# A change to a kernel

A Trainium2 kernel in Tile. Each change is traced through the code before it is run; then its result is given, and at the end why.

## The inputs

From the reference program:

~~~python
D_MODEL = 1024
BATCH = 1
SEQ = 1024
DEPTH = 1
D_RNN = D_MODEL
RG_HEADS = 4
RG_BLOCK = D_RNN // RG_HEADS
RG_C = 8.0
CONV4_WIDTH = 4
D_CONV = D_MODEL
CONV3_WIDTH = 3
D_FF = ((8 * D_MODEL + 3 * 256 - 1) // (3 * 256)) * 256
PLE_DIM = 256
EPS = 1e-6
IN_SPLITS = (D_RNN, D_RNN, D_CONV, D_CONV, D_CONV, D_MODEL, D_MODEL)
W_IN = sum(IN_SPLITS)
IN_OFFSETS = tuple(int(v) for v in np.cumsum(IN_SPLITS)[:-1])
kernel_name = "hybrid_rglru_shortconv_block"
_drawn_inputs = setup_inputs
def setup_inputs(seed: int = 0) -> dict:
    key = jax.random.key(seed)
    ks = jax.random.split(key, 20)
    def nrm(k, shape, fan_in):
        return jax.random.normal(k, shape, jnp.float32) * (fan_in ** -0.5)
    def gain(k, shape):
        return 1.0 + 0.05 * jax.random.normal(k, shape, jnp.float32)
    def bias(k, shape):
        return 0.02 * jax.random.normal(k, shape, jnp.float32)
    x = jax.random.normal(ks[0], (BATCH, SEQ, D_MODEL), jnp.float32)
    p = jax.random.normal(ks[1], (DEPTH, BATCH, SEQ, PLE_DIM), jnp.float32)
    g_mix = gain(ks[2], (DEPTH, D_MODEL))
    w_in = nrm(ks[3], (DEPTH, D_MODEL, W_IN), D_MODEL)
    conv4_w = nrm(ks[4], (DEPTH, CONV4_WIDTH, D_RNN), CONV4_WIDTH)
    conv4_b = bias(ks[5], (DEPTH, D_RNN))
    w_rg_r = nrm(ks[6], (DEPTH, RG_HEADS, RG_BLOCK, RG_BLOCK), RG_BLOCK)
    b_rg_r = bias(ks[7], (DEPTH, RG_HEADS, RG_BLOCK))
    w_rg_i = nrm(ks[8], (DEPTH, RG_HEADS, RG_BLOCK, RG_BLOCK), RG_BLOCK)
    b_rg_i = bias(ks[9], (DEPTH, RG_HEADS, RG_BLOCK))
    a_c = jax.random.uniform(ks[10], (DEPTH, D_RNN), jnp.float32, minval=0.9, maxval=0.999)
    a0 = a_c ** (1.0 / RG_C)
    lru_lambda = jnp.log(a0) - jnp.log1p(-a0)
    conv3_w = nrm(ks[11], (DEPTH, CONV3_WIDTH, D_CONV), CONV3_WIDTH)
    w_out = nrm(ks[12], (DEPTH, D_MODEL, D_MODEL), D_MODEL)
    g_ffn = gain(ks[13], (DEPTH, D_MODEL))
    w_gate_up = nrm(ks[14], (DEPTH, D_MODEL, 2 * D_FF), D_MODEL)
    w_down = nrm(ks[15], (DEPTH, D_FF, D_MODEL), D_FF)
    g_ple = gain(ks[16], (DEPTH, D_MODEL))
    w_ple_gate = nrm(ks[17], (DEPTH, D_MODEL, D_MODEL), D_MODEL)
    w_ple = nrm(ks[18], (DEPTH, PLE_DIM, D_MODEL), PLE_DIM)
    g_final = gain(ks[19], (D_MODEL,))
    return {"x": x, "p": p, "g_mix": g_mix, "w_in": w_in, "conv4_w": conv4_w,
            "conv4_b": conv4_b, "w_rg_r": w_rg_r, "b_rg_r": b_rg_r, "w_rg_i": w_rg_i,
            "b_rg_i": b_rg_i, "lru_lambda": lru_lambda, "conv3_w": conv3_w, "w_out": w_out,
            "g_ffn": g_ffn, "w_gate_up": w_gate_up, "w_down": w_down, "g_ple": g_ple,
            "w_ple_gate": w_ple_gate, "w_ple": w_ple, "g_final": g_final}
def setup_inputs(seed=0):
    import zlib
    import numpy as np
    out = dict(_drawn_inputs(seed))
    spreads = {}
    factors = {'b_rg_r': 62.554, 'b_rg_i': 38.711, 'g_ple': 7.587}
    for name, (base, spread) in spreads.items():
        noise = np.random.default_rng([zlib.crc32(name.encode()), seed]).standard_normal(out[name].shape)
        drawn = base * np.exp(spread * noise) if base else spread * noise
        out[name] = __import__('jax').numpy.asarray(drawn.astype(out[name].dtype))
    for name, factor in factors.items():
        out[name] = (out[name] * factor).astype(out[name].dtype)
    return out
~~~

## The kernel

This version passes the check below.

~~~python
from contextlib import ExitStack, nullcontext
import numpy as np
import concourse.bass as bass
import concourse.tile as tile
from concourse import mybir
from concourse.masks import make_identity
from concourse._compat import with_exitstack
F32 = mybir.dt.float32
F32R = mybir.dt.float32r
BF16 = mybir.dt.bfloat16
AF = mybir.ActivationFunctionType
ALU = mybir.AluOpType
P = 128
T = 1024
D = 1024
H = 512
DFF = 2816
NF = DFF // P
EPS = 1e-6
LEAD = 4
C_W4, C_B4, C_BR, C_BI, C_LAM, C_W3, C_GM, C_GF, C_GP, NCST = 0, 32, 40, 48, 56, 64, 88, 96, 104, 112
RX, RY, CB, CC, CX, GR, GC = range(7)
SECTION_ORDER = (RX, CC, CX, CB, GC, GR, RY)
PAIRS = [(h, s) for h in range(4) for s in SECTION_ORDER]
@with_exitstack
def kernel_body(ctx, tc, x, pT, w_in, w_gu, w_rg, w_out, w_down, w_pg, w_ple, cst, g_fin, out):
    nc = tc.nc
    def pool(st, name, bufs):
        return st.enter_context(tc.tile_pool(name=name, bufs=bufs, reuse_waits="tile"))
    cp = ctx.enter_context(tc.tile_pool(name="cp", bufs=1))
    ops = ctx.enter_context(tc.tile_pool(name="ops", bufs=7))
    sm = ctx.enter_context(tc.tile_pool(name="sm", bufs=2))
    pp = ctx.enter_context(tc.tile_pool(name="pp", bufs=8, space=bass.MemoryType.PSUM))
    m_d = tc.dram_tile([D, T], F32, name="m_d")
    act_d = tc.dram_tile([DFF, T], F32, name="act_d")
    x2_d = tc.dram_tile([T, D], F32, name="x2_d")
    x3_d = tc.dram_tile([T, D], F32, name="x3_d")
    pe_d = tc.dram_tile([T, D], F32, name="pe_d")
    def bank(name):
        return pp.tile([P, H], F32, tag="ps", name=name)
    def sooner(n):
        return tc.high_priority(offset=n) if n else nullcontext()
    ident = cp.tile([P, P], F32, name="ident")
    make_identity(nc, ident)
    cs = cp.tile([P, NCST], F32, name="cs")
    negc = cp.tile([P, 8], F32, name="negc")
    posc = cp.tile([P, 8], F32, name="posc")
    def col(c):
        return cs[:, c:c + 1]
    def split(hi, lo, src):
        nc.scalar.copy(hi, src)
        nc.vector.tensor_sub(lo, src, hi.bitcast(F32))
    def op_of(pieces, name):
        t = ops.tile([P, 2, 4, H], F32R, tag="op", name=name)
        k = 0
        for q in pieces:
            n = q.shape[1]
            split(t[:, 0, k:k + n], t[:, 1, k:k + n], q)
            k += n
        return t
    def each(fn, out, a, b):
        for o, i, j in zip(out, a, b):
            fn(o, i, j)
        return out
    add, sub = nc.vector.tensor_add, nc.vector.tensor_sub
    def halves(t, nk=4):
        return [t[:, 0:2], t[:, 2:nk]]
    def mm(ps, lhs, rhs, first, last, start):
        for n, (i, j) in enumerate(((1, 0), (0, 1), (0, 0))):
            nc.tensor.matmul(ps, lhs(i), rhs(j), start=start and first and n == 0,
                             stop=last and n == 2, skip_group_check=not start)
    def squares(ss, n, piece, jp):
        junk = jp.tile([P, D], BF16, tag="junk", name="junk", bufs=1)
        nc.scalar.activation(junk[:, :piece.shape[1]], piece, AF.Square, accum_out=ss[:, n:n + 1])
    def rstd(ss, nb):
        parts = ss.shape[1] // nb
        v = sm.tile([P, nb], F32, name="rv")
        if parts == 2:
            add(v, ss[:, 0:nb], ss[:, nb:2 * nb])
            ss = v
        nc.vector.tensor_scalar(out=v, in0=ss, scalar1=1.0 / D, scalar2=EPS, op0=ALU.mult, op1=ALU.add)
        s = sm.tile([P, nb], F32, name="rs")
        nc.scalar.sqrt(s, v)
        y = sm.tile([P, nb], F32, name="ry")
        nc.vector.reciprocal(y, s)
        t = sm.tile([P, nb], F32, name="rt")
        nc.vector.tensor_mul(t, y, y)
        nc.vector.tensor_mul(t, t, v)
        nc.vector.tensor_scalar(out=t, in0=t, scalar1=-0.5, scalar2=1.5, op0=ALU.mult, op1=ALU.add)
        z = sm.tile([P, nb], F32, name="rz")
        nc.vector.tensor_mul(z, y, t)
        return z
    def norm_half(xt, ss, gc, piece, spread):
        y = rstd(ss, 4)
        for b in range(4):
            if spread:
                nc.vector.tensor_scalar_mul(xt[b], xt[b], y[:, b:b + 1])
            else:
                nc.scalar.activation(xt[b], xt[b], AF.Copy, scale=y[:, b:b + 1])
        quarters = []
        for kh in range(2):
            q = [piece(), piece()]
            for k in range(4):
                kk = 4 * kh + k
                ps = bank("tp")
                for b in range(4):
                    nc.tensor.transpose(ps[:, b * P:(b + 1) * P], xt[b][:, kk * P:(kk + 1) * P], ident)
                dst = q[k // 2][:, k % 2]
                if spread and k % 2:
                    nc.vector.tensor_scalar_mul(dst, ps, col(gc + kk))
                else:
                    nc.scalar.activation(dst, ps, AF.Copy, scale=col(gc + kk))
            quarters.append(q)
        return quarters
    def right_operands(r11, r21, half1):
        o = [op_of(r11, "b11"), op_of(r21, "b21")]
        r12, r22 = half1()
        o.append(op_of(each(sub, r11, r12, r11), "t1"))
        o.append(op_of(each(sub, r11, r22, r11), "t2"))
        o.append(op_of(r22, "b22"))
        o.append(op_of(each(sub, r12, r22, r12), "t3"))
        o.append(op_of(each(sub, r21, r21, r11), "t4"))
        return o
    def stream(st, srcs, hops, take, pump=lambda: None, ahead=4, early=0):
        wp, wr, ev, ws, wq = st
        made = [0]
        n_pairs = len(srcs)
        seq = []
        for q in range(min(LEAD, n_pairs)):
            seq += [(q, 1), (q, 2)]
        for q in range(n_pairs):
            nxt = [(q + 1, i) for i in (1, 2)] if LEAD <= q + 1 < n_pairs else []
            main = [(q, 5), (q, 6), (q, 3), (q, 7)]
            if q and seq[-1] == (q - 1, 4) and q < LEAD:
                seq[-1:] = [main[0], (q - 1, 4)]
                main = main[1:]
            seq += main + nxt[:1] + [(q, 4)] + nxt[1:]
        raws, dma = {}, [None]
        def raw(q, blk):
            if (q, blk) not in raws:
                t = wr.tile([P, 8, P], F32, tag="wr", name="raw")
                dma[0] = nc.sync.dma_start(out=t, in_=srcs[q][blk])
                raws[q, blk] = t[:, 0:4], t[:, 4:8]
            return raws[q, blk]
        def tmp(fn, a, b, name):
            t = ws.tile([P, 4, P], F32, tag="ws", name=name)
            fn(t, a, b)
            return t
        sums = {}
        def left(q, i):
            if i == 1:
                s = raw(q, 0)[0]
            elif i == 2:
                s = raw(q, 0)[1]
                if q < LEAD:
                    del raws[q, 0]
            elif i == 5:
                (a11, a12), (a21, a22) = raw(q, 0), raw(q, 1)
                s = tmp(add, a21, a22, "s1")
                sums[q, 6] = tmp(sub, s, a11, "s2")
            elif i == 6:
                s = sums[q, 6]
                (a11, a12), (a21, a22) = raw(q, 0), raw(q, 1)
                sums[q, 3] = tmp(sub, a12, s, "s4")
            elif i == 3:
                s = sums[q, 3]
            elif i == 7:
                s = tmp(sub, raw(q, 0)[0], raw(q, 1)[0], "s3")
            else:
                s = raw(q, 1)[1]
            made[0] += 1
            t = (wq if made[0] % 7 == 0 else wp).tile([P, 2, 4, P], F32R, tag="wop", name="wop")
            split(t[:, 0], t[:, 1], s)
            return t
        def keep(ps, name):
            t = ev.tile([P, H], F32, tag="ev", name=name)
            with tc.high_priority(offset=400):
                nc.scalar.copy(t, ps)
            return t
        order = (1, 2, 5, 6, 3, 7, 4)
        queue = []
        for i in range(ahead):
            with tc.high_priority(offset=150):
                queue.append(left(*seq[i]))
        X, Y, s1, p5, u2 = {}, {}, {}, {}, {}
        for n, (q, i) in enumerate(seq):
            w = queue.pop(0)
            if n + ahead < len(seq):
                with sooner(150 if n + ahead < 2 * LEAD else 0):
                    queue.append(left(*seq[n + ahead]))
            if i == 1:
                ps = X[q] = bank("X")
            elif i == 2:
                ps = bank("Z")
            elif i == 5:
                ps = Y[q] = bank("Y")
            else:
                ps = (Y if i == 3 else X)[q]
            r = hops[order.index(i)]
            with sooner(150 if n < early else 0):
                for k in range(4):
                    mm(ps, lambda s: w[:, s, k, :], lambda s: r[:, s, k, :], k == 0, k == 3, i in (1, 2, 5))
            if i == 1:
                s1[q] = keep(ps, "s1")
            elif i == 2:
                take(q)(0, 0, ps, s1.pop(q))
            elif i == 5:
                p5[q] = keep(ps, "p5")
            elif i == 6:
                u2[q] = keep(ps, "u2")
            elif i == 3:
                take(q)(0, 1, ps, u2.pop(q))
            elif i == 7:
                take(q)(1, 1, ps, p5.pop(q))
            else:
                take(q)(1, 0, ps, None)
            pump()
        return dma[0].ins
    def outer(a, b, s1, nk, acc, after=lambda i: None, mid=lambda: None):
        def prep(i):
            if i == 1:
                return op_of(a[0, 0], "a11"), op_of(b[0, 0], "b11")
            if i == 2:
                return op_of(a[0, 1], "a12"), op_of(b[1, 0], "b21")
            if i == 5:
                each(add, s1, a[1, 0], a[1, 1])
                each(sub, b[0, 0], b[0, 1], b[0, 0])
                return op_of(s1, "s1"), op_of(b[0, 0], "t1")
            if i == 6:
                each(sub, a[1, 0], a[0, 0], a[1, 0])
                each(sub, a[0, 0], s1, a[0, 0])
                each(sub, b[0, 0], b[1, 1], b[0, 0])
                return op_of(a[0, 0], "s2"), op_of(b[0, 0], "t2")
            if i == 3:
                each(sub, a[0, 1], a[0, 1], a[0, 0])
                return op_of(a[0, 1], "s4"), op_of(b[1, 1], "b22")
            if i == 7:
                each(sub, b[0, 1], b[1, 1], b[0, 1])
                return op_of(a[1, 0], "s3"), op_of(b[0, 1], "t3")
            each(sub, b[1, 0], b[1, 0], b[0, 0])
            return op_of(a[1, 1], "a22"), op_of(b[1, 0], "t4")
        order = (1, 2, 5, 6, 3, 7, 4)
        gives = {1: (0, 0), 2: (0, 0), 5: (1, 1), 6: (0, 1), 3: (0, 1), 7: (1, 1), 4: (1, 0)}
        queue = [prep(1), prep(2)]
        X = [bank("X") for _ in range(4)]
        Y = None
        for n, i in enumerate(order):
            ao, bo = queue.pop(0)
            if 0 < n < 5:
                queue.append(prep(order[n + 2]))
            if i == 2:
                banks = [bank("Z") for _ in range(4)]
            elif i == 5:
                banks = Y = [bank("Y") for _ in range(4)]
            else:
                banks = Y if i == 3 else X
            for tb in range(4):
                for k in range(nk):
                    mm(banks[tb], lambda s: ao[:, s, k, tb * P:(tb + 1) * P], lambda s: bo[:, s, k, :],
                       k == 0, k == nk - 1, i in (1, 2, 5))
                with tc.high_priority(offset=100):
                    acc(gives[i][0] * 4 + tb, gives[i][1], banks[tb])
            after(i)
            if i == 1:
                mid()
                queue.append(prep(5))
    def load(pieces, src, r0, c0):
        for q in pieces:
            n = q.shape[1]
            nc.sync.dma_start(out=q, in_=src[r0:r0 + n * P, c0:c0 + H].rearrange("(k p) t -> p k t", p=P))
            r0 += n * P
    class Frame:
        def __init__(self, st, name, nq):
            self.pq = pool(st, name + "q", nq)
            self.pb = pool(st, name + "b", 4)
            self.pa = pool(st, name + "a", 4)
            self.pr = pool(st, name + "r", 4)
            self.pj = pool(st, name + "j", 1)
        def q(self, name, nk=4):
            return halves(self.pq.tile([P, 4, H], F32, tag="q", name=name), nk)
        def xs(self, name="xt"):
            return [(self.pa if b < 4 else self.pb).tile([P, D], F32, tag="x", name=name) for b in range(8)]
        def r(self):
            return self.pr.tile([P, 2, H], F32, tag="r", name="r")
        def r_late(self):
            return self.pa.tile([P, 2, H], F32, tag="x", name="r_late")
    def x_pieces():
        for half, dh in ((0, 0), (1, 1), (0, 1), (1, 0)):
            for b in range(4 * half, 4 * half + 4):
                yield b, dh
    def load_x(src, xt, part=None):
        for b, dh in x_pieces():
            nc.sync.dma_start(out=xt[b][:, dh * H:(dh + 1) * H], in_=src[b * P:(b + 1) * P, dh * H:(dh + 1) * H])
    def stats():
        return [sm.tile([P, 8], F32, name="ss") for _ in range(2)]
    def residual(xt, ss, fr, last, store):
        def acc(b, dh, ps):
            piece = xt[b][:, dh * H:(dh + 1) * H]
            add(piece, ps, piece)
        def after(i):
            if not last:
                return
            half, dh = {3: (0, 1), 7: (1, 1), 4: (1, 0)}.get(i, (None, None))
            if half is None:
                return
            if i == 3:
                for b in range(4):
                    squares(ss[0], b, xt[b][:, 0:H], fr.pj)
                    nc.sync.dma_start(out=store[b * P:(b + 1) * P, 0:H], in_=xt[b][:, 0:H])
            for b in range(4 * half, 4 * half + 4):
                piece = xt[b][:, dh * H:(dh + 1) * H]
                squares(ss[half], 4 * dh + b % 4, piece, fr.pj)
                nc.sync.dma_start(out=store[b * P:(b + 1) * P, dh * H:(dh + 1) * H], in_=piece)
        return acc, after
    def stream_pools(st):
        wr = pool(st, "wr", 4)
        wp, ev, ws = pool(st, "wp", 6), pool(st, "ev", 3), pool(st, "ws", 3)
        return wp, wr, ev, ws, pool(st, "wq", 1)
    with ExitStack() as st:
        fr = Frame(st, "p0", 5)
        warm = sm.tile([P, 1], F32, name="warm", bufs=1)
        nc.vector.memset(warm, 1.0)
        nc.scalar.sqrt(warm, warm)
        prow, wple = fr.q("prow"), fr.q("wple")
        pl, wl = (ops.tile([P, 2, 4, H], F32R, tag="op", name=n) for n in ("o_p", "o_wple"))
        for h in range(2):
            for t, o, src in ((prow, pl, pT), (wple, wl, w_ple)):
                nc.sync.dma_start(out=t[h], in_=src[:, h * H:(h + 1) * H].rearrange("(k p) t -> p k t", p=P))
                split(o[:, 0, 2 * h:2 * h + 2], o[:, 1, 2 * h:2 * h + 2], t[h])
        xt = fr.xs()
        for b in range(8):
            nc.sync.dma_start(out=xt[b], in_=x[b * P:(b + 1) * P, :])
            if b == 0:
                nc.sync.dma_start(out=cs, in_=cst)
        ss = stats()
        def ple(dh):
            for tb in range(8):
                ps = bank("ple")
                c = (tb % 4) * P
                for k in range(2):
                    mm(ps, lambda s: pl[:, s, 2 * (tb // 4) + k, c:c + P], lambda s: wl[:, s, 2 * dh + k, :],
                       k == 0, k == 1, True)
                t = fr.pj.tile([P, H], F32, tag="peo", name="peo", bufs=2)
                nc.scalar.copy(t, ps)
                nc.sync.dma_start(out=pe_d[tb * P:(tb + 1) * P, dh * H:(dh + 1) * H], in_=t)
        ple(0)
        for b in range(4):
            squares(ss[0], b, xt[b], fr.pj)
        r11, r21 = norm_half(xt[0:4], ss[0][:, 0:4], C_GM, fr.r, True)
        ple(1)
        def half1():
            for b in range(4):
                squares(ss[1], b, xt[4 + b], fr.pj)
            return norm_half(xt[4:8], ss[1][:, 0:4], C_GM, fr.r_late, True)
        hops = right_operands(r11, r21, half1)
    with ExitStack() as st:
        sp = stream_pools(st)
        wp, wr = sp[:2]
        zp = pool(st, "zp", 12)
        tp = pool(st, "tp", 6)
        store = {}
        def ztile(name):
            return zp.tile([P, H + 4], F32, tag="z", name=name)
        def ttile(name):
            return tp.tile([P, H], F32, tag="t", name=name)
        def gathered(dst, psum, sb):
            with tc.high_priority(offset=400):
                if sb is None:
                    nc.scalar.copy(dst, psum)
                else:
                    add(dst, psum, sb)
        def halo(sec, h, blk, width):
            a, b = store[sec, h, blk, 0], store[sec, h, blk, 1]
            nc.vector.memset(a[:, 4 - width:4], 0.0)
            nc.vector.tensor_copy(b[:, 4 - width:4], a[:, H + 4 - width:H + 4])
        def both(sec, h, blk):
            return (sec, h, blk, 0) in store and (sec, h, blk, 1) in store
        def recurrence(h):
            prev = [None, None]
            for half in range(2):
                xc = []
                for blk in range(2):
                    c = 2 * h + blk
                    xr = store.pop((RX, h, blk, half))
                    t = ttile("xc")
                    nc.scalar.activation(t, xr[:, 4:H + 4], AF.Identity, scale=col(C_W4 + 24 + c), bias=col(C_B4 + c))
                    for k in (2, 1, 0):
                        nc.vector.scalar_tensor_tensor(out=t, in0=xr[:, k + 1:k + 1 + H], scalar=col(C_W4 + 8 * k + c),
                                                       in1=t, op0=ALU.mult, op1=ALU.add)
                    xc.append(t)
                    yield
                xo = []
                for blk in range(2):
                    t = wp.tile([P, 2, H], F32R, tag="wop", name="xo")
                    split(t[:, 0], t[:, 1], xc[blk])
                    xo.append(t)
                raw = wr.tile([P, 2, 2, 256], F32, tag="wr", name="rg_raw")
                nc.sync.dma_start(out=raw, in_=w_rg[h])
                gates = {}
                for g, b in ((0, C_BR), (1, C_BI)):
                    rw = wp.tile([P, 2, 2, 256], F32R, tag="wop", name="rg_w")
                    split(rw[:, 0], rw[:, 1], raw[:, g])
                    for blk in range(2):
                        ps = bank("rg")
                        for it in range(2):
                            mm(ps, lambda s: rw[:, s, it, blk * P:(blk + 1) * P], lambda s: xo[it][:, s],
                               it == 0, it == 1, True)
                        t = ttile("gate")
                        nc.scalar.activation(t, ps, AF.Sigmoid, bias=col(b + 2 * h + blk))
                        gates[blk, g] = t
                    yield
                for blk in range(2):
                    nc.vector.tensor_mul(xc[blk], xc[blk], gates[blk, 1])
                yield
                a = []
                for blk in range(2):
                    c = 2 * h + blk
                    r = gates[blk, 0]
                    t = ttile("a")
                    nc.scalar.activation(t, r, AF.Exp, scale=negc[:, c:c + 1])
                    nc.scalar.activation(r, r, AF.Tanh, scale=posc[:, c:c + 1])
                    a.append(t)
                for blk in range(2):
                    t = bank("m2")
                    r = gates[blk, 0]
                    nc.scalar.activation(t, a[blk], AF.Square)
                    nc.vector.scalar_tensor_tensor(out=r, in0=t, scalar=1.0, in1=r, op0=ALU.add, op1=ALU.mult)
                yield
                for blk in range(2):
                    nc.scalar.sqrt(gates[blk, 0], gates[blk, 0])
                for blk in range(2):
                    nc.vector.tensor_mul(xc[blk], xc[blk], gates[blk, 0])
                    hs = ztile("hs")[:, 0:H]
                    nc.vector.tensor_tensor_scan(out=hs, data0=a[blk], data1=xc[blk],
                                                 initial=0.0 if half == 0 else prev[blk][:, H - 1:H],
                                                 op0=ALU.mult, op1=ALU.add)
                    prev[blk] = hs
                    store["h", h, blk, half] = hs
                yield
        lam = cs[:, C_LAM:C_LAM + 8]
        def tiny(name):
            return sm.tile([P, 8], F32, name=name, bufs=1)
        neg, e, s, q, w = tiny("neg"), tiny("e"), tiny("s"), tiny("q"), tiny("w")
        nc.vector.tensor_scalar_mul(neg, lam, -1.0)
        nc.vector.tensor_tensor(out=w, in0=neg, in1=lam, op=ALU.max)
        nc.scalar.activation(e, w, AF.Exp, scale=-1.0)
        nc.vector.tensor_scalar_add(q, e, 2.0)
        nc.vector.reciprocal(q, q)
        nc.vector.tensor_mul(s, e, q)
        nc.vector.tensor_mul(q, s, s)
        nc.vector.memset(w, 1.0 / 19)
        for n in (17, 15, 13, 11, 9, 7, 5, 3, 1):
            nc.vector.tensor_mul(w, w, q)
            nc.vector.tensor_scalar_add(w, w, 1.0 / n)
        nc.vector.tensor_mul(w, w, s)
        nc.vector.tensor_scalar_mul(w, w, 2.0)
        nc.vector.tensor_scalar_max(neg, neg, 0.0)
        nc.vector.tensor_add(w, w, neg)
        nc.vector.tensor_scalar_mul(posc, w, 8.0)
        nc.vector.tensor_scalar_mul(negc, w, -8.0)
        work = []
        count = [0]
        def pump():
            count[0] += 1
            if count[0] % 2 == 0 and work and next(work[0], False) is False:
                work.pop(0)
        def need(key):
            while key not in store:
                next(work[0])
            return store[key]
        def gate_v(h, blk, half):
            key = h, blk, half
            if ("v", *key) not in store:
                return
            v = store["v", *key]
            for sec in (CB, GC):
                if (sec, *key) in store:
                    nc.vector.tensor_mul(v, v, store.pop((sec, *key)))
        def taker(h, sec):
            def take(blk, half, psum, sb):
                key = (h, blk, half)
                if sec in (RX, CC):
                    t = store[sec, *key] = ztile("z")
                    gathered(t[:, 4:H + 4], psum, sb)
                    if sec == RX and both(RX, h, blk):
                        halo(RX, h, blk, 3)
                        if both(RX, h, 1 - blk):
                            work.append(recurrence(h))
                    return
                t = ztile("z")[:, 0:H]
                fn = {RY: AF.Gelu_apprx_tanh, GR: AF.Sigmoid, GC: AF.Sigmoid}.get(sec)
                if fn is not None and sb is None:
                    nc.scalar.activation(t, psum, fn)
                else:
                    gathered(t, psum, sb)
                    if fn is not None:
                        nc.scalar.activation(t, t, fn)
                if sec == CX:
                    c = store.pop((CC, *key))
                    nc.vector.tensor_mul(c[:, 4:H + 4], c[:, 4:H + 4], t)
                    store[CX, *key] = c
                    if both(CX, h, blk):
                        halo(CX, h, blk, 2)
                        cc = 2 * h + blk
                        for hf in range(2):
                            s = store.pop((CX, h, blk, hf))
                            v = ztile("v")[:, 0:H]
                            nc.scalar.activation(v, s[:, 4:H + 4], AF.Copy, scale=col(C_W3 + 16 + cc))
                            for k in (1, 0):
                                nc.vector.scalar_tensor_tensor(out=v, in0=s[:, k + 2:k + 2 + H],
                                                               scalar=col(C_W3 + 8 * k + cc), in1=v,
                                                               op0=ALU.mult, op1=ALU.add)
                            store["v", h, blk, hf] = v
                            gate_v(h, blk, hf)
                elif sec in (CB, GC):
                    store[sec, *key] = t
                    gate_v(*key)
                elif sec == GR:
                    hs = need(("h", *key))
                    g = store["g", *key] = t
                    nc.vector.tensor_mul(g, g, hs)
                else:
                    v = store.pop(("v", *key))
                    nc.vector.tensor_mul(t, t, store.pop(("g", *key)))
                    add(v, v, t)
                    r0 = (2 * h + blk) * P
                    nc.sync.dma_start(out=m_d[r0:r0 + P, half * H:(half + 1) * H], in_=v)
            return take
        loaded = stream(sp, [w_in[s * 4 + h] for h, s in PAIRS], hops, lambda n: taker(*PAIRS[n]), pump=pump, early=1)
    def raw_pair(name):
        t = ops.tile([P, 2, 4, H], F32, tag="op", name=name)
        return t
    with ExitStack() as st:
        fr = Frame(st, "p2", 5)
        r1 = raw_pair("a11b11")
        a = {(0, 0): halves(r1[:, 0])}
        b = {(0, 0): halves(r1[:, 1])}
        with tc.issue_after(loaded):
            load(a[0, 0], m_d, 0, 0)
            load(b[0, 0], w_out, 0, 0)
        a[0, 1], b[1, 0] = fr.q("a12"), fr.q("b21")
        load(a[0, 1], m_d, H, 0)
        load(b[1, 0], w_out, H, 0)
        xt = fr.xs()
        bc = raw_pair("bc")
        b[0, 1], b[1, 1] = halves(bc[:, 0]), halves(bc[:, 1])
        with tc.issue_after(loaded):
            load(b[0, 1], w_out, 0, H)
        a[1, 0], a[1, 1] = fr.q("a21"), fr.q("a22")
        load(a[1, 0], m_d, 0, H)
        load(a[1, 1], m_d, H, H)
        load_x(x, xt)
        load(b[1, 1], w_out, H, H)
        ss = stats()
        acc, after = residual(xt, ss, fr, True, x2_d)
        q_r = []
        def after2(i):
            after(i)
            if i == 3:
                q_r.extend(norm_half(xt[0:4], ss[0], C_GF, fr.r, False))
        outer(a, b, fr.q("s1"), 4, acc, after2)
        hops = right_operands(*q_r, lambda: norm_half(xt[4:8], ss[1], C_GF, fr.r_late, True))
    with ExitStack() as st:
        sp = stream_pools(st)
        ap = pool(st, "ap", 10)
        held = {}
        def swiglu(f):
            def take(blk, half, psum, sb):
                t = psum
                if sb is not None:
                    t = ap.tile([P, H], F32, tag="a", name="a")
                    with tc.high_priority(offset=400):
                        add(t, psum, sb)
                if blk == 0:
                    nc.scalar.activation(t, t, AF.Silu)
                    held[f, half] = t
                else:
                    r = held.pop((f, half))
                    nc.vector.tensor_mul(r, t, r)
                    nc.sync.dma_start(out=act_d[f * P:(f + 1) * P, half * H:(half + 1) * H], in_=r)
            return take
        loaded = stream(sp, [w_gu[f] for f in range(NF)], hops, swiglu, early=3)
    with ExitStack() as st:
        fr = Frame(st, "p4", 5)
        chunks = ((0, 3), (6, 4), (14, 4))
        r1 = raw_pair("a11b11")
        qs = [fr.q(n) for n in ("a12", "b21", "a21", "a22", "s1")]
        bc = raw_pair("bc")
        xt = fr.xs()
        ss = stats()
        q_r = []
        for n, (f0, nk) in enumerate(chunks):
            k = [[q[0], q[1][:, 0:nk - 2]] for q in qs]
            a = {(0, 0): halves(r1[:, 0], nk), (0, 1): k[0], (1, 0): k[2], (1, 1): k[3]}
            b = {(0, 0): halves(r1[:, 1], nk), (1, 0): k[1], (0, 1): halves(bc[:, 0], nk), (1, 1): halves(bc[:, 1], nk)}
            r0, rh = f0 * P, nk * P
            with tc.issue_after(loaded):
                load(a[0, 0], act_d, r0, 0)
                load(b[0, 0], w_down, r0, 0)
            load(a[0, 1], act_d, r0 + rh, 0)
            load(b[1, 0], w_down, r0 + rh, 0)
            with tc.issue_after(loaded):
                load(b[0, 1], w_down, r0, H)
            load(a[1, 0], act_d, r0, H)
            load(a[1, 1], act_d, r0 + rh, H)
            if n == 0:
                load_x(x2_d, xt)
            load(b[1, 1], w_down, r0 + rh, H)
            acc, after = residual(xt, ss, fr, n == 2, x3_d)
            def after4(i):
                after(i)
                if n == 2 and i == 3:
                    q_r.extend(norm_half(xt[0:4], ss[0], C_GP, fr.r, False))
            outer(a, b, k[4], nk, acc, after4)
        raws = {(j, dh): fr.q("b") for dh in range(2) for j in range(2)}
        right = {}
        for dh in range(2):
            for j in range(2):
                load(raws[j, dh], w_pg, j * H, dh * H)
        def op_b(dh):
            for j in range(2):
                right[j, dh] = op_of(raws[j, dh], "b")
        def op_in_x(pieces, name):
            t = [[fr.pa.tile([P, 2, H], F32R, tag="x", name=name) for _ in range(2)] for _ in range(2)]
            for n, q in enumerate(pieces):
                split(t[0][n], t[1][n], q)
            return lambda s, k: t[s][k // 2][:, k % 2]
        def op_a(quarters):
            o = [op_of(quarters[0], "a")]
            return [lambda s, k: o[0][:, s, k], op_in_x(quarters[1], "a")]
        gf = fr.pj.tile([P, D], F32, tag="gf", name="gf")
        nc.sync.dma_start(out=gf, in_=g_fin)
        fin, fss = {}, {}
        def gate(b, dh, left):
            ps = bank("pg")
            c = (b % 4) * P
            for n, (i, j) in enumerate(((1, 0), (0, 1), (0, 0))):
                for k in range(8):
                    nc.tensor.matmul(ps, left[k // 4](i, k % 4)[:, c:c + P], right[k // 4, dh][:, j, k % 4, :],
                                     start=n + k == 0, stop=n == 2 and k == 7)
            if b not in fin:
                t = fin[b] = fr.pq.tile([P, 2, D], F32, tag="q", name="fin")
                nc.sync.dma_start(out=t[:, 0], in_=x3_d[b * P:(b + 1) * P, :])
                nc.sync.dma_start(out=t[:, 1], in_=pe_d[b * P:(b + 1) * P, :])
                fss[b] = sm.tile([P, 2], F32, name="fss", bufs=4)
            cols = slice(dh * H, (dh + 1) * H)
            xr, pr = fin[b][:, 0, cols], fin[b][:, 1, cols]
            nc.scalar.activation(ps, ps, AF.Sigmoid)
            nc.vector.tensor_mul(pr, ps, pr)
            add(xr, xr, pr)
            squares(fss[b], dh, xr, fr.pj)
            if dh == 0:
                return
            y = rstd(fss[b], 1)
            xr = fin[b][:, 0]
            nc.vector.scalar_tensor_tensor(out=xr, in0=xr, scalar=y, in1=gf, op0=ALU.mult, op1=ALU.mult)
            nc.sync.dma_start(out=out[b * P:(b + 1) * P, :], in_=xr)
        left0 = op_a(q_r)
        op_b(0)
        for b in range(2):
            gate(b, 0, left0)
        op_b(1)
        late = [p for n in ("r12", "r22") for p in fr.q(n)]
        q_late = norm_half(xt[4:8], ss[1], C_GP, lambda: late.pop(0), True)
        for b in range(2, 4):
            gate(b, 0, left0)
        left1 = [op_of(q_late[0], "a"), op_of(q_late[1], "a")]
        left1 = [lambda s, k, o=o: o[:, s, k] for o in left1]
        for b in range(4):
            gate(b, 1, left0)
        for b in range(4, 8):
            for dh in range(2):
                gate(b, dh, left1)
def _columns(a):
    a = np.asarray(a).reshape(-1, 8, P)
    return a.transpose(2, 0, 1).reshape(P, -1)
def _pair_rows(w):
    n = w.shape[1]
    return np.ascontiguousarray(w.reshape(8, P, n, 2, P).transpose(2, 3, 1, 0, 4))
def _arrays(x, p, g_mix, w_in, conv4_w, conv4_b, w_rg_r, b_rg_r, w_rg_i, b_rg_i, lru_lambda, conv3_w, w_out,
            g_ffn, w_gate_up, w_down, g_ple, w_ple_gate, w_ple, g_final):
    c = np.ascontiguousarray
    n = lambda a: np.asarray(a)
    gu = n(w_gate_up)[0].reshape(D, 2, NF, P).transpose(0, 2, 1, 3)
    rg = np.stack([n(w_rg_r)[0], n(w_rg_i)[0]])
    return {
        "x": c(n(x)[0]),
        "pT": c(n(p)[0, 0].T),
        "w_in": _pair_rows(n(w_in)[0].reshape(D, 28, 2, P)),
        "w_gu": _pair_rows(gu),
        "w_rg": c(rg.reshape(2, 4, 2, P, 256).transpose(1, 3, 0, 2, 4)),
        "w_out": c(n(w_out)[0]),
        "w_down": c(n(w_down)[0]),
        "w_pg": c(n(w_ple_gate)[0]),
        "w_ple": c(n(w_ple)[0]),
        "cst": c(np.concatenate([_columns(n(a)[0]) for a in (conv4_w, conv4_b, b_rg_r, b_rg_i, lru_lambda, conv3_w,
                                                              g_mix, g_ffn, g_ple)], axis=1)),
        "g_fin": c(np.broadcast_to(n(g_final), (P, D))),
    }
def build(nc, arrays):
    args = [nc.dram_tensor(f"in_{k}", a.shape, mybir.dt.from_np(a.dtype), kind="ExternalInput").ap()
            for k, a in arrays.items()]
    out = nc.dram_tensor("out_0", (T, D), F32, kind="ExternalOutput").ap()
    with tile.TileContext(nc) as tc:
        kernel_body(tc, *args, out)
def kernel(**inputs):
    import concourse.bacc as bacc
    from concourse.bass_utils import run_bass_kernel_spmd as run
    arrays = _arrays(**inputs)
    nc = bacc.Bacc("TRN2", target_bir_lowering=False, num_devices=1)
    build(nc, arrays)
    r = run(nc, [{f"in_{k}": a for k, a in arrays.items()}], core_ids=[0])
    return r.results[0]["out_0"].reshape(1, T, D)
~~~

## The check

Each version is built for the chip and then run in the instruction-level simulator with its race detector on. The run must end, and the outputs must be finite and agree with the reference within bounds. A version can fail by a data race, a semaphore race, a deadlock, NaN or inf, wrong values, a read of memory that it has not written, or a refusal by the build. The simulator fills memory that was never written with NaN and refuses most reads of bytes that still belong to an earlier tile. Tile gives a tile its slot at its first write; tiles of one tag take their slots in the order in which the code first writes them, while other ready work may be reordered; a deadlock over slots is found when the kernel is built.

## Change 1, to the kernel above

~~~diff
--- before.py
+++ after.py
@@ -124,6 +124,7 @@
     def stream(st, srcs, hops, take, pump=lambda: None, ahead=4, early=0):
         wp, wr, ev, ws, wq = st
         made = [0]
+        made_of = [0, 0, 0]
         n_pairs = len(srcs)
         seq = []
         for q in range(min(LEAD, n_pairs)):
@@ -147,7 +148,7 @@
             fn(t, a, b)
             return t
         sums = {}
-        def left(q, i):
+        def source(q, i):
             if i == 1:
                 s = raw(q, 0)[0]
             elif i == 2:
@@ -168,26 +169,36 @@
                 s = tmp(sub, raw(q, 0)[0], raw(q, 1)[0], "s3")
             else:
                 s = raw(q, 1)[1]
+            return (s,)
+        def high(s):
             made[0] += 1
             t = (wq if made[0] % 7 == 0 else wp).tile([P, 2, 4, P], F32R, tag="wop", name="wop")
-            split(t[:, 0], t[:, 1], s)
+            nc.scalar.copy(t[:, 0], s)
+            return t, s
+        def low(t, s):
+            sub(t[:, 1], s, t[:, 0].bitcast(F32))
             return t
+        steps = [(source, ahead + 2), (high, ahead + 1), (low, ahead)]
+        ready = [list(seq), [], [], []]
+        def advance(n):
+            for j, (fn, lead) in enumerate(steps):
+                k = made_of[j]
+                while k < min(n + lead, len(seq)):
+                    with sooner(150 if k < 2 * LEAD else 0):
+                        ready[j + 1].append(fn(*ready[j][k]))
+                    k += 1
+                made_of[j] = k
         def keep(ps, name):
             t = ev.tile([P, H], F32, tag="ev", name=name)
             with tc.high_priority(offset=400):
                 nc.scalar.copy(t, ps)
             return t
         order = (1, 2, 5, 6, 3, 7, 4)
-        queue = []
-        for i in range(ahead):
-            with tc.high_priority(offset=150):
-                queue.append(left(*seq[i]))
+        advance(0)
         X, Y, s1, p5, u2 = {}, {}, {}, {}, {}
         for n, (q, i) in enumerate(seq):
-            w = queue.pop(0)
-            if n + ahead < len(seq):
-                with sooner(150 if n + ahead < 2 * LEAD else 0):
-                    queue.append(left(*seq[n + ahead]))
+            w = ready[3][n]
+            advance(n + 1)
             if i == 1:
                 ps = X[q] = bank("X")
             elif i == 2:
@@ -378,56 +389,69 @@
         def recurrence(h):
             prev = [None, None]
             for half in range(2):
-                xc = []
+                xc, xo, gates, a = [], [], {}, []
                 for blk in range(2):
                     c = 2 * h + blk
-                    xr = store.pop((RX, h, blk, half))
                     t = ttile("xc")
-                    nc.scalar.activation(t, xr[:, 4:H + 4], AF.Identity, scale=col(C_W4 + 24 + c), bias=col(C_B4 + c))
+                    nc.scalar.activation(t, store[RX, h, blk, half][:, 4:H + 4], AF.Identity,
+                                         scale=col(C_W4 + 24 + c), bias=col(C_B4 + c))
+                    xc.append(t)
+                raw = wr.tile([P, 2, 2, 256], F32, tag="wr", name="rg_raw")
+                nc.sync.dma_start(out=raw, in_=w_rg[h])
+                yield
+                for blk in range(2):
+                    c = 2 * h + blk
+                    xr, t = store.pop((RX, h, blk, half)), xc[blk]
                     for k in (2, 1, 0):
                         nc.vector.scalar_tensor_tensor(out=t, in0=xr[:, k + 1:k + 1 + H], scalar=col(C_W4 + 8 * k + c),
                                                        in1=t, op0=ALU.mult, op1=ALU.add)
-                    xc.append(t)
                     yield
-                xo = []
                 for blk in range(2):
                     t = wp.tile([P, 2, H], F32R, tag="wop", name="xo")
-                    split(t[:, 0], t[:, 1], xc[blk])
+                    nc.scalar.copy(t[:, 0], xc[blk])
                     xo.append(t)
-                raw = wr.tile([P, 2, 2, 256], F32, tag="wr", name="rg_raw")
-                nc.sync.dma_start(out=raw, in_=w_rg[h])
-                gates = {}
-                for g, b in ((0, C_BR), (1, C_BI)):
-                    rw = wp.tile([P, 2, 2, 256], F32R, tag="wop", name="rg_w")
-                    split(rw[:, 0], rw[:, 1], raw[:, g])
+                yield
+                rw = wp.tile([P, 2, 2, 256], F32R, tag="wop", name="rg_w")
+                nc.scalar.copy(rw[:, 0], raw[:, 0])
+                for blk in range(2):
+                    sub(xo[blk][:, 1], xc[blk], xo[blk][:, 0].bitcast(F32))
+                yield
+                sub(rw[:, 1], raw[:, 0], rw[:, 0].bitcast(F32))
+                yield
+                for g, bias in ((0, C_BR), (1, C_BI)):
                     for blk in range(2):
                         ps = bank("rg")
                         for it in range(2):
                             mm(ps, lambda s: rw[:, s, it, blk * P:(blk + 1) * P], lambda s: xo[it][:, s],
                                it == 0, it == 1, True)
-                        t = ttile("gate")
-                        nc.scalar.activation(t, ps, AF.Sigmoid, bias=col(b + 2 * h + blk))
-                        gates[blk, g] = t
+                        t = gates[blk, g] = ttile("gate")
+                        nc.scalar.activation(t, ps, AF.Sigmoid, bias=col(bias + 2 * h + blk))
+                    if g == 0:
+                        rw = wp.tile([P, 2, 2, 256], F32R, tag="wop", name="rg_w")
+                        nc.scalar.copy(rw[:, 0], raw[:, 1])
+                        yield
+                        sub(rw[:, 1], raw[:, 1], rw[:, 0].bitcast(F32))
                     yield
                 for blk in range(2):
                     nc.vector.tensor_mul(xc[blk], xc[blk], gates[blk, 1])
-                yield
-                a = []
-                for blk in range(2):
                     c = 2 * h + blk
                     r = gates[blk, 0]
                     t = ttile("a")
                     nc.scalar.activation(t, r, AF.Exp, scale=negc[:, c:c + 1])
                     nc.scalar.activation(r, r, AF.Tanh, scale=posc[:, c:c + 1])
                     a.append(t)
-                for blk in range(2):
-                    t = bank("m2")
+                squared = [bank("m2"), bank("m2")]
+                for blk in range(2):
+                    nc.scalar.activation(squared[blk], a[blk], AF.Square)
+                yield
+                for blk in range(2):
                     r = gates[blk, 0]
-                    nc.scalar.activation(t, a[blk], AF.Square)
-                    nc.vector.scalar_tensor_tensor(out=r, in0=t, scalar=1.0, in1=r, op0=ALU.add, op1=ALU.mult)
+                    nc.vector.scalar_tensor_tensor(out=r, in0=squared[blk], scalar=1.0, in1=r,
+                                                   op0=ALU.add, op1=ALU.mult)
                 yield
                 for blk in range(2):
                     nc.scalar.sqrt(gates[blk, 0], gates[blk, 0])
+                yield
                 for blk in range(2):
                     nc.vector.tensor_mul(xc[blk], xc[blk], gates[blk, 0])
                     hs = ztile("hs")[:, 0:H]
@@ -458,11 +482,16 @@
         nc.vector.tensor_add(w, w, neg)
         nc.vector.tensor_scalar_mul(posc, w, 8.0)
         nc.vector.tensor_scalar_mul(negc, w, -8.0)
-        work = []
-        count = [0]
+        work, due, count = [], [], [0]
+        def later(n, fn):
+            due.append((count[0] + n, fn))
         def pump():
             count[0] += 1
-            if count[0] % 2 == 0 and work and next(work[0], False) is False:
+            now = [fn for n, fn in due if n <= count[0]]
+            due[:] = [(n, fn) for n, fn in due if n > count[0]]
+            for fn in now:
+                fn()
+            if work and next(work[0], False) is False:
                 work.pop(0)
         def need(key):
             while key not in store:
@@ -494,31 +523,25 @@
                 else:
                     gathered(t, psum, sb)
                     if fn is not None:
-                        nc.scalar.activation(t, t, fn)
+                        later(1, lambda: nc.scalar.activation(t, t, fn))
+                later(2 if fn is not None else 1, lambda: use(t, *key))
+            def use(t, *key):
+                h, blk, half = key
                 if sec == CX:
                     c = store.pop((CC, *key))
                     nc.vector.tensor_mul(c[:, 4:H + 4], c[:, 4:H + 4], t)
                     store[CX, *key] = c
                     if both(CX, h, blk):
                         halo(CX, h, blk, 2)
-                        cc = 2 * h + blk
-                        for hf in range(2):
-                            s = store.pop((CX, h, blk, hf))
-                            v = ztile("v")[:, 0:H]
-                            nc.scalar.activation(v, s[:, 4:H + 4], AF.Copy, scale=col(C_W3 + 16 + cc))
-                            for k in (1, 0):
-                                nc.vector.scalar_tensor_tensor(out=v, in0=s[:, k + 2:k + 2 + H],
-                                                               scalar=col(C_W3 + 8 * k + cc), in1=v,
-                                                               op0=ALU.mult, op1=ALU.add)
-                            store["v", h, blk, hf] = v
-                            gate_v(h, blk, hf)
+                        later(1, lambda: conv3(h, blk, 0))
+                        later(2, lambda: conv3(h, blk, 1))
                 elif sec in (CB, GC):
                     store[sec, *key] = t
                     gate_v(*key)
                 elif sec == GR:
                     hs = need(("h", *key))
-                    g = store["g", *key] = t
-                    nc.vector.tensor_mul(g, g, hs)
+                    store["g", *key] = t
+                    nc.vector.tensor_mul(t, t, hs)
                 else:
                     v = store.pop(("v", *key))
                     nc.vector.tensor_mul(t, t, store.pop(("g", *key)))
@@ -526,7 +549,21 @@
                     r0 = (2 * h + blk) * P
                     nc.sync.dma_start(out=m_d[r0:r0 + P, half * H:(half + 1) * H], in_=v)
             return take
+        def conv3(h, blk, half):
+            c = 2 * h + blk
+            s = store.pop((CX, h, blk, half))
+            v = ztile("v")[:, 0:H]
+            nc.scalar.activation(v, s[:, 4:H + 4], AF.Copy, scale=col(C_W3 + 16 + c))
+            def rest():
+                for k in (1, 0):
+                    nc.vector.scalar_tensor_tensor(out=v, in0=s[:, k + 2:k + 2 + H], scalar=col(C_W3 + 8 * k + c),
+                                                   in1=v, op0=ALU.mult, op1=ALU.add)
+                store["v", h, blk, half] = v
+                gate_v(h, blk, half)
+            later(1, rest)
         loaded = stream(sp, [w_in[s * 4 + h] for h, s in PAIRS], hops, lambda n: taker(*PAIRS[n]), pump=pump, early=1)
+        while due or work:
+            pump()
     def raw_pair(name):
         t = ops.tile([P, 2, 4, H], F32, tag="op", name=name)
         return t
~~~

### Trace

1. The diff, in order.
 - `stream`: `left` becomes `source`, `high` and `low`, run by `advance` with leads 6, 5 and 4. Tags `wr` (4 slots), `ws` (3), `wop` (6 in `wp`, 1 in `wq`).
 - `recurrence`: more yields, an earlier `rg_raw`, and xo and rw split over several yields. Tags `wop`, `wr`, `t` (6), `ps` (8), `z` (12).
 - `pump`: every hop, with a `due` list through `later`.
 - `taker`: post-processing moves into `use`; the convolution moves into `conv3` and `rest`.
 - After the stream: `while due or work: pump()`.

2. `advance`: does `ready[3][n]` exist when it is read? `advance(0)` makes sources 0..5, highs 0..4, lows 0..3. Hop n reads `ready[3][n]`, then `advance(n + 1)` carries lows to n+4. Tuples fit: `(q, i)` into `source`, `(s,)` into `high`, `(t, s)` into `low`. `min(..., len(seq))` stops the tail. The high and low halves of `wop` are both written before the matmul, with the formula of `split`. Closed.

3. The order of `seq`. Indices 0..7 are blocks 1 and 2 of q=0..3; 8..11 are 5,6,3,7 of q=0; 12 is 5 of q=1, 13 is 4 of q=0. Index 27 is 1 of q=4, then 4 of q=3, 2 of q=4, and from there 5,6,3,7,1',4,2' repeats. `made[0] % 7 == 0` picks 6, 13, 20, 27, 34; from 27 on this is block 1, but for the stream's last tile, so block 1 sits in `wq`.

4. Can `ws` jam? Sources 8, 9 and 11 write s1 and s2, s4, s3. s3 needs s1's slot, freed by high and low of index 8. Source 12 writes the next s1 and s2, needing lows 9 and 10. Low 10 is coded just after source 12, but it waits on no `ws` tile; its `wop` tile was first written earlier. No cycle.

5. Can `wr` jam, now that `rg_raw` is held from yield 1 to the second `sub` of raw? At source 5' of a steady pair, (q,0) is freed by `s3`, and (q,1), (q+1,0), `rg_raw`, (q+1,1) make four. The lead: recurrence(0) is appended at hop 13 and takes `rg_raw` in that pump; source 22 then needs (3,0) and (3,1) beside (2,1) and `rg_raw`, four again, with (2,0) freed by source 21 and (1,1) by low 18. Source 27 waits only for low 23. The release of `rg_raw` is never required.

6. Can `wop` deadlock through PSUM order? The two xo tiles live until the second gate's matmuls, and banks are first written in code order. Let rw0 be written in pump n0, when highs reach n0+5. The g=0 banks and rw1 come in pump n0+2 (highs to n0+7), the g=1 banks in pump n0+3.
 For rw0, only tiles n0+3..n0+5 can be stuck behind the g=0 banks: at most three, plus two xo, five of six.
 For rw1, rw0 is releasable, since its matmuls need hops up to n0+2 only. Stuck tiles lie in n0+4..n0+7. In the window 1',4,2',5', 4 accumulates into an existing bank and can run, 1' is in `wq`, so 2' and 5' remain. The window 4,2',5',6' has two, as X' already exists; 2',5',6',3' has three. Three plus two xo is five, leaving one slot.
 For recurrence(0) itself, n0 is 17; tiles 20..24 hold only index 22 as a new bank. The second half has n0 = 30; 34 (`wq`), 36 and 37 are stuck. Slots remain.

7. `t` tag: xc0, xc1 and four gates fill six. `a` for blk 0 comes after `tensor_mul(xc[0], xc[0], gates[0, 1])`, which frees gates[0,1]; blk 1 likewise. The next half's xc waits for the scan, which needs a `z` slot, counted next.

8. `z` tag. A half has 13 yields, so hs of (0, blk, 0) is allocated in pump 25. Still held then: the two second-half RX tiles and four v (`conv3` for blk 0 in pumps 21 and 22, for blk 1 in 24 and 25, each before the work step). The c tiles are freed by their own `rest`. Six plus two hs is eight of twelve. At the first v: four c, two RX, one CB, one CX, eight. In GR: four v, four hs, one or two new, ten. RX of the next head overlaps only the last delayed RY `use`, whose frees need no new `z` tile.

9. `ps` tag: two m2 banks are now live together. Beside them X, Y, X' and Z give six; in the lead the X banks of q=2 and 3 and a Y are live at the gates. The m2 banks are freed by the `scalar_tensor_tensor`, which needs only r and them. One PSUM input and an SBUF r in that instruction is legal by the Trainium skill's PSUM page, which allows VectorE at most one tensor from PSUM.

10. Does `later` let a reader run before its writer is coded? A `take` at hop n sees count n, so `later(1)` runs in that same hop's pump and `later(2)` in the next. The sigmoid therefore precedes `use`. In `use`, CX pops CC, gathered at once by an earlier hop (CC at 3, CX at 5 for (0,0)). `halo` runs once both halves are stored, before `conv3`, and `rest` one pump after its ACT write. `gate_v` is called both from `rest` and from CB and GC, so either order applies both factors. Closures bind `t`, `fn`, `key` of one call, and `h, blk, half` are local to `use`.

11. GR: key (0,0,0) is used in pump 37, hs exists since 25; (0,0,1) is taken at hop 39, hs from yield 26 in pump 38. `need` finds its key without stepping an ended generator. RY comes a section later, so `"g"` and the gated `"v"` are stored. `next(work[0], False)` returns None at a yield, so only an ended generator is popped. The drain loop ends and runs inside the pools' `ExitStack`, so every `m_d` store is coded before the next phase reads it.

12. Values in `recurrence`: the first conv tap reads `store[...]`, the later ones the popped same tile. `rw` is reassigned only after the g=0 matmuls are coded, and `raw[:, 1]` fills both halves before g=1. The renamed `bias` indexes C_BR then C_BI. Formulas are unchanged.

13. Weighing: the riskiest new access is the first write of the second `rg_w` with xo held and highs a hop further ahead. It closes because block 1 falls in `wq`, leaving at most three stuck tiles beside two xo. Names, order, values and the other tags close too. The forecast is a pass, with slot order as the remaining risk.

Verdict before the run: it passes the check (chance of passing: 85 in 100).

### Result

The version passed the check.

## Why change 1 passed

A near version deadlocked:

~~~text
DeadlockException: Deadlock detected!
Tile raw_2252 (needed by I-2253, InstDMACopy from kernel.py::143) is waiting for a slot of tag 'wr' of pool 'wr' (bufs=4); all of that tag's slots are held by raw_1949, raw_2062, raw_2141, rg_raw_2019.
Tile rg_w_2081 (needed by I-2082, InstTensorCopy from kernel.py::51) is waiting for a slot of tag 'wop' of pool 'wp' (bufs=6); all of that tag's slots are held by wop_1955, wop_1979, wop_2044, wop_2064, xo_2013, xo_2016.
Tile s3_2224 (needed by I-2225, InstTensorTensor from kernel.py::148) is waiting for a slot of tag 'ws' of pool 'ws' (bufs=3); all of that tag's slots are held by s1_2143, s2_2145, s4_2164.
[cut]
~~~

From that version to this one (the hunks that bear on the fault; 5 others are left out):

~~~diff
--- before.py
+++ after.py
@@ -390,26 +390,34 @@
             prev = [None, None]
             for half in range(2):
-                xc = []
+                xc, xo, gates, a = [], [], {}, []
                 for blk in range(2):
                     c = 2 * h + blk
-                    xr = store.pop((RX, h, blk, half))
                     t = ttile("xc")
-                    nc.scalar.activation(t, xr[:, 4:H + 4], AF.Identity, scale=col(C_W4 + 24 + c), bias=col(C_B4 + c))
+                    nc.scalar.activation(t, store[RX, h, blk, half][:, 4:H + 4], AF.Identity,
+                                         scale=col(C_W4 + 24 + c), bias=col(C_B4 + c))
+                    xc.append(t)
+                raw = wr.tile([P, 2, 2, 256], F32, tag="wr", name="rg_raw")
+                nc.sync.dma_start(out=raw, in_=w_rg[h])
+                yield
+                for blk in range(2):
+                    c = 2 * h + blk
+                    xr, t = store.pop((RX, h, blk, half)), xc[blk]
                     for k in (2, 1, 0):
                         nc.vector.scalar_tensor_tensor(out=t, in0=xr[:, k + 1:k + 1 + H], scalar=col(C_W4 + 8 * k + c),
                                                        in1=t, op0=ALU.mult, op1=ALU.add)
-                    xc.append(t)
                     yield
-                xo = []
                 for blk in range(2):
                     t = wp.tile([P, 2, H], F32R, tag="wop", name="xo")
-                    split(t[:, 0], t[:, 1], xc[blk])
+                    nc.scalar.copy(t[:, 0], xc[blk])
                     xo.append(t)
-                raw = wr.tile([P, 2, 2, 256], F32, tag="wr", name="rg_raw")
-                nc.sync.dma_start(out=raw, in_=w_rg[h])
-                gates = {}
-                for g, b in ((0, C_BR), (1, C_BI)):
-                    rw = wp.tile([P, 2, 2, 256], F32R, tag="wop", name="rg_w")
-                    split(rw[:, 0], rw[:, 1], raw[:, g])
+                yield
+                rw = wp.tile([P, 2, 2, 256], F32R, tag="wop", name="rg_w")
+                nc.scalar.copy(rw[:, 0], raw[:, 0])
+                for blk in range(2):
+                    sub(xo[blk][:, 1], xc[blk], xo[blk][:, 0].bitcast(F32))
+                yield
+                sub(rw[:, 1], raw[:, 0], rw[:, 0].bitcast(F32))
+                yield
+                for g, bias in ((0, C_BR), (1, C_BI)):
                     for blk in range(2):
                         ps = bank("rg")
@@ -417,13 +425,14 @@
                             mm(ps, lambda s: rw[:, s, it, blk * P:(blk + 1) * P], lambda s: xo[it][:, s],
                                it == 0, it == 1, True)
-                        t = ttile("gate")
-                        nc.scalar.activation(t, ps, AF.Sigmoid, bias=col(b + 2 * h + blk))
-                        gates[blk, g] = t
+                        t = gates[blk, g] = ttile("gate")
+                        nc.scalar.activation(t, ps, AF.Sigmoid, bias=col(bias + 2 * h + blk))
+                    if g == 0:
+                        rw = wp.tile([P, 2, 2, 256], F32R, tag="wop", name="rg_w")
+                        nc.scalar.copy(rw[:, 0], raw[:, 1])
+                        yield
+                        sub(rw[:, 1], raw[:, 1], rw[:, 0].bitcast(F32))
                     yield
                 for blk in range(2):
                     nc.vector.tensor_mul(xc[blk], xc[blk], gates[blk, 1])
-                yield
-                a = []
-                for blk in range(2):
                     c = 2 * h + blk
                     r = gates[blk, 0]
@@ -470,9 +483,14 @@
         nc.vector.tensor_scalar_mul(posc, w, 8.0)
         nc.vector.tensor_scalar_mul(negc, w, -8.0)
-        work = []
-        count = [0]
+        work, due, count = [], [], [0]
+        def later(n, fn):
+            due.append((count[0] + n, fn))
         def pump():
             count[0] += 1
-            if count[0] % 2 == 0 and work and next(work[0], False) is False:
+            now = [fn for n, fn in due if n <= count[0]]
+            due[:] = [(n, fn) for n, fn in due if n > count[0]]
+            for fn in now:
+                fn()
+            if work and next(work[0], False) is False:
                 work.pop(0)
         def need(key):
~~~

The tightest place is the second `rg_w`. Both `xo` tiles stay held until the g=1 matmuls, which need that `rg_w`. The other four of six `wp` slots hold stream tiles, and those whose PSUM bank is first written after the "rg" banks cannot finish.

In the near version one generator step takes the `rg_w` slot, splits it and writes the g=1 banks. Highs run five hops ahead, so hops m+1 to m+5 lie behind those banks. The message shows `rg_w_2081` refused, with `xo_2013`, `xo_2016` and four `wop` tiles holding all six. Likely the window was blocks 2, 5, 6, 3, 7: 6 runs into its existing bank. 7 waits because the u2 `keep` must follow p5 in tag `ev`. The `wr` and `ws` waits follow from it.

Here `if g == 0:` takes the second `rg_w` and copies its high half, then two yields, one on each side of the `sub`, precede the g=1 banks. With a pump on every hop they come two hops later, so only m+3 to m+5 can be stuck: three tiles plus two `xo`, five of six. The slot rule is the one stated for Tile in the check; the six and the lead are code.

On a chip. No chip run of this version is shown, and a pass in the simulator leaves that open.

The trace in hindsight. Step 6 decided it, and named the right tag and tiles. Step 6 is false in "the g=1 banks in pump n0+3": the `yield` before the `sub` and the one after it put them in pump n0+4. The window is therefore n0+5 to n0+7, not "n0+4..n0+7". For the second half, with n0 = 30, it is 35 to 37, so 34 is not stuck; 36 and 37 are. The error was conservative: at most three stuck tiles still holds, without needing block 1 in `wq`, so the reason in step 13, "because block 1 falls in `wq`", is false too. The pass settles the slot doubts of steps 4 to 9 for this build. Step 7 overstates one wait: the next half's `xc` tiles need only the slots of `gates[blk, 0]`, which the `tensor_mul` coded before each scan frees, so they do not depend on the scan's `z` slot. No step rested on left-out lines.

To carry over. When a stream runs ahead through a shared tag, count the tiles whose PSUM banks come after a side job's banks and the tiles that wait for one of those in another way (as 7 does through tag `ev`), add the tiles that job holds, and compare with the slots. Count every yield between the side job's slot and its banks.
